# A change to a kernel

A Trainium2 kernel in Tile. Each change is traced through the code before it is run; then its result is given, and at the end why.

## The inputs

From the reference program:

~~~python
D_MODEL = 2048
BATCH = 1
SEQ = 256
DEPTH = 2
N_MIXERS = 2
N_MLA_LAYERS = (DEPTH + 1) // 2
N_GDN_LAYERS = DEPTH // 2
RMS_EPS = 1e-6
MLA_HEADS = 16
MLA_Q_RANK = 512
MLA_KV_RANK = 512
MLA_NOPE_DIM = 128
MLA_ROPE_DIM = 64
MLA_V_DIM = 128
MLA_QK_DIM = MLA_NOPE_DIM + MLA_ROPE_DIM
MLA_IN_DIM = MLA_Q_RANK + MLA_KV_RANK + MLA_ROPE_DIM
ROPE_THETA = 10000.0
Q_BLOCK = 128
GDN_QK_HEADS = 16
GDN_V_HEADS = 32
GDN_HEAD_DIM_K = 128
GDN_HEAD_DIM_V = 128
GDN_KEY_DIM = GDN_QK_HEADS * GDN_HEAD_DIM_K
GDN_VALUE_DIM = GDN_V_HEADS * GDN_HEAD_DIM_V
GDN_CONV_DIM = 2 * GDN_KEY_DIM + GDN_VALUE_DIM
GDN_IN_DIM = GDN_CONV_DIM + GDN_VALUE_DIM + 2 * GDN_V_HEADS
GDN_CONV = 4
GDN_CHUNK = 64
D_FF = 5632
FFN_CONV = 3
kernel_name = "hybrid_mla_gdn_convffn"
_drawn_inputs = setup_inputs
def setup_inputs(seed: int = 0) -> dict:
    key = jax.random.key(seed)
    ks = iter(jax.random.split(key, 32))
    def nrm(shape, scale):
        return jax.random.normal(next(ks), shape, jnp.float32) * scale
    def gain(shape):
        return 1.0 + nrm(shape, 0.02)
    D = D_MODEL
    x = jax.random.normal(next(ks), (BATCH, SEQ, D), jnp.float32)
    offs = jax.random.randint(next(ks), (BATCH, 1), 0, 1024, dtype=jnp.int32)
    positions = (jnp.arange(SEQ, dtype=jnp.int32)[None, :] + offs).astype(jnp.int32)
    nm, ng = N_MLA_LAYERS, N_GDN_LAYERS
    A = jax.random.uniform(next(ks), (ng, GDN_V_HEADS), jnp.float32, 1.0, 16.0)
    dt = jnp.exp(jax.random.uniform(next(ks), (ng, GDN_V_HEADS), jnp.float32,
                                    math.log(1e-3), math.log(0.1)))
    return {
        "x": x,
        "positions": positions,
        "mla_norm": gain((nm, D)),
        "mla_w_in": nrm((nm, D, MLA_IN_DIM), D ** -0.5),
        "mla_q_norm": gain((nm, MLA_Q_RANK)),
        "mla_kv_norm": gain((nm, MLA_KV_RANK)),
        "mla_w_uq": nrm((nm, MLA_Q_RANK, MLA_HEADS * MLA_QK_DIM), MLA_Q_RANK ** -0.5),
        "mla_w_ukv": nrm((nm, MLA_KV_RANK, MLA_HEADS * (MLA_NOPE_DIM + MLA_V_DIM)), MLA_KV_RANK ** -0.5),
        "mla_w_o": nrm((nm, MLA_HEADS * MLA_V_DIM, D), (MLA_HEADS * MLA_V_DIM) ** -0.5),
        "gdn_norm": gain((ng, D)),
        "gdn_w_in": nrm((ng, D, GDN_IN_DIM), D ** -0.5),
        "gdn_conv_w": nrm((ng, GDN_CONV, GDN_CONV_DIM), GDN_CONV ** -0.5),
        "gdn_a_log": jnp.log(A),
        "gdn_dt_bias": dt + jnp.log(-jnp.expm1(-dt)),
        "gdn_out_norm": gain((ng, GDN_HEAD_DIM_V)),
        "gdn_w_o": nrm((ng, GDN_VALUE_DIM, D), GDN_VALUE_DIM ** -0.5),
        "ffn_norm": gain((DEPTH, D)),
        "ffn_w_up": nrm((DEPTH, D, 2 * D_FF), D ** -0.5),
        "ffn_conv_w": nrm((DEPTH, FFN_CONV, 2 * D_FF), FFN_CONV ** -0.5),
        "ffn_conv_b": nrm((DEPTH, 2 * D_FF), 0.01),
        "ffn_w_down": nrm((DEPTH, D_FF, D), D_FF ** -0.5),
        "final_norm": gain((D,)),
    }
def setup_inputs(seed=0):
    import zlib
    import numpy as np
    out = dict(_drawn_inputs(seed))
    spreads = {}
    factors = {'mla_norm': 6.275,
     'mla_q_norm': 8.0,
     'mla_kv_norm': 7.813,
     'gdn_norm': 3.553,
     'gdn_out_norm': 19.327,
     'ffn_conv_b': 32.911,
     'final_norm': 7.635,
     'ffn_norm': 8.0}
    for name, (base, spread) in spreads.items():
        noise = np.random.default_rng([zlib.crc32(name.encode()), seed]).standard_normal(out[name].shape)
        drawn = base * np.exp(spread * noise) if base else spread * noise
        out[name] = __import__('jax').numpy.asarray(drawn.astype(out[name].dtype))
    for name, factor in factors.items():
        out[name] = (out[name] * factor).astype(out[name].dtype)
    return out
~~~

## The kernel

This version passes the check below. Parts that the changes do not touch are left out, as marked.

~~~python
import math
import numpy as np
import concourse.bacc as _bacc
import concourse.bass as bass
import concourse.tile as tile
from concourse import mybir
from concourse.bass_utils import run_bass_kernel_spmd
F32 = mybir.dt.float32
F32R = mybir.dt.float32r
I32 = mybir.dt.int32
AF = mybir.ActivationFunctionType
ALU = mybir.AluOpType
E = mybir.EngineType
ENGINES = {E.PE, E.Activation, E.DVE, E.Pool, E.SP}
AX = mybir.AxisListType
PSUM = bass.MemoryType.PSUM
DRAM = bass.MemoryType.DRAM
P = 128
T = 256
D = 2048
KD = D // P
EPS = 1e-6
MLA_H = 16
RANK = 512
NOPE = 128
ROPE = 64
QK = NOPE + ROPE
THETA = 10000.0
QKH = 16
VH = 32
KEY = 2048
VAL = 4096
CONV_DIM = 2 * KEY + VAL
DFF = 5632
NFT = 2 * DFF // P
NEG = -3.0e38
WB = 4
ORDER = "q0 v0 q1 z0 v1 q2 z1 v2 q3 o0 z2 v3 o1 q4 z3 v4 o2 q5 z4 v5 q6 o3 z5 q7 v6 o4 z6 v7 o5 z7 o6 o7"
V_MLA = 0
V_GDN = V_MLA + 16
V_FFN = V_GDN + 16
V_FIN = V_FFN + 32
V_QN = V_FIN + 16
V_KVN = V_QN + 4
V_ON = V_KVN + 4
V_FCW = V_ON + 1
V_FCB = V_FCW + 2 * 3 * NFT
V_GCW = V_FCB + 2 * NFT
V_ALOG = V_GCW + 4 * (CONV_DIM // P)
V_DTB = V_ALOG + 1
NV = V_DTB + 1
C_ID = 0
C_TRI = 128
C_REST = 256
C_CMASK = 384
C_FREQ = 512
C_SIGN = 513
C_AB = 514
NCONST = 515
def shape_consts():
    c = np.zeros((P, NCONST), np.float32)
    i = np.arange(P)
    c[:, C_ID:C_ID + P] = np.eye(P)
    c[:, C_TRI:C_TRI + P] = i[:, None] <= i[None, :]
    c[:, C_REST:C_REST + P] = i[:, None] > i[None, :]
    c[:, C_CMASK:C_CMASK + P] = np.where(i[None, :] <= i[:, None], 0.0, NEG)
    f = THETA ** (-np.arange(0, ROPE, 2, dtype=np.float64) / ROPE)
    c[:, C_FREQ] = f.astype(np.float32)[i % 32]
    c[:, C_SIGN] = np.where((i // 32) % 2 == 0, -1.0, 1.0)
    c[:, C_AB] = np.where(i < 96, -1.0, 1.0)
    return c
def bc(ap, pos, n):
    a = ap.unsqueeze(pos)
    s = list(a.shape)
    s[pos] = n
    return a.broadcast_to(s)
class Flow:
    def __init__(self, trunk):
        self.t = trunk
        self.steps, self.tasks, self.events = [], [], set()
        self.now = 0
        self.used = {"acc": 0, "m": 0}
    def step(self, load, products, opens=False, needs=None):
        self.steps.append([load, products, opens, needs, None])
    def banks(self, n):
        while self.used["m"] + n > 4:
            yield 1
        self.used["m"] += n
    def release(self, n, of="m"):
        self.used[of] -= n
    def mark(self, *e):
        self.events.add(e)
    def until(self, *e):
        while e not in self.events:
            yield 1
    def spawn(self, gen, wait=1):
        self.tasks.append([self.now + wait, gen])
    def run_tasks(self):
        for task in list(self.tasks):
            if task[0] <= self.now:
                r = next(task[1], None)
                if r is None:
                    self.tasks.remove(task)
                else:
                    task[0] = self.now + r
# ... lines 106 to 125 left out
class Trunk:
    def __init__(self, tc, d, pools):
        self.tc, self.nc, self.d = tc, tc.nc, d
        self.cp, self.wp, self.hp, self.sp, self.acc, self.mp, self.dp = pools
        self.uid = 0
    def n(self, s):
        self.uid += 1
        return f"{s}_{self.uid}"
    def misc(self):
        return self.mp.tile([P, 512], F32, tag="m", name=self.n("m"))
    def setup(self):
        nc, cp = self.nc, self.cp
        self.const = cp.tile([P, NCONST], F32, name="const")
        self.vec = cp.tile([P, NV], F32, name="vec")
        self.h = [self.hp.tile([P, 4, T], F32, name=f"h{g}", tag=f"h{g}") for g in range(4)]
# ... lines 141 to 147 left out
        for nm, v in (("d", 1.0 / D), ("r", 1.0 / RANK)):
            t = cp.tile([P, P], F32, name=f"ones_{nm}")
# ... lines 150 to 152 left out
        for i, v in enumerate((EPS,)):
            t = cp.tile([P, 1], F32, name=f"eps{i}")
            nc.gpsimd.memset(t, v)
            self.eps[v] = t
        t = cp.tile([P, 1], F32, name="warm")
        nc.scalar.activation(t, self.eps[EPS], AF.Identity)
        self.x2 = [self.hp.tile([P, 4, 2, T], F32R, name=f"x2{g}", tag=f"x2{g}") for g in range(4)]
    def weights(self, src, shape, views=None, split=None):
        return self.split(self.load(src, shape), split or shape, views)
    def load(self, src, shape):
        raw = self.wp.tile([P] + shape, F32, tag="raw", name=self.n("raw"), bufs=5)
        for part, sv in (src if isinstance(src, list) else [(slice(None), src)]):
            self.nc.sync.dma_start(raw[:, :, part], sv)
        return raw
    def split(self, raw, shape, views=None):
        nc = self.nc
        wh = self.wp.tile([P] + shape, F32R, tag="wh", name=self.n("wh"), bufs=WB)
        wl = self.wp.tile([P] + shape, F32R, tag="wl", name=self.n("wl"), bufs=WB)
        for dst, of in views or ((lambda t: t, lambda t: t),):
            nc.scalar.activation(dst(wh), of(raw), AF.Copy)
            nc.vector.tensor_tensor(dst(wl), of(raw), dst(wh).bitcast(F32), ALU.subtract)
        return wh, wl
    def chunk(self, w, r0, c0, nk=2, cols=512, views=None):
        return self.weights(w[r0:r0 + nk * P, c0:c0 + cols].rearrange("(k p) m -> p k m", p=P), [nk, cols], views)
    def mm3(self, ps, ws, xs, start, stop):
        wh, wl = ws
        xh, xl = xs
        mm = self.nc.tensor.matmul
        mm(ps, wh, xh, start=start, stop=False, skip_group_check=True)
        mm(ps, wh, xl, start=False, stop=False, skip_group_check=True)
        mm(ps, wl, xh, start=False, stop=stop, skip_group_check=True)
    def banks(self):
        return [self.acc.tile([P, 512], F32, tag="acc", name=self.n("acc")) for _ in range(2)]
    def columns(self, ps, wt, k0, first, last, xs, nk=2):
        wh, wl = wt
        for k in range(nk):
            xh, xl = xs(k0 + k)
            for n in range(4):
                c = slice(n * P, n * P + P)
                self.mm3(ps[n // 2][:, (n % 2) * T:(n % 2) * T + T],
                         (wh[:, k, c], wl[:, k, c]), (xh, xl),
                         first and k == 0 and n % 2 == 0, last and k == nk - 1)
    def wide(self, w, r0, c0, nk, x2, ps=None, last=True):
        mm = self.nc.tensor.matmul
        first = ps is None
        if first:
            ps = [(self.acc if n % 2 else self.mp).tile([P, 512], F32, tag="acc" if n % 2 else "m",
# ... lines 200 to 211 left out
    def x_of(self, k):
        x = self.x2[k // 4][:, k % 4]
        return x[:, 0, :], x[:, 1, :]
    def group_d(self, w, c0, before=None):
        ps = self.banks()
        self.rows(ps, w, 0, c0, KD, self.x_of, before=before)
        return ps
    def rows(self, ps, w, r0, c0, nk, xs, first=True, last=True, before=None):
        for k in range(0, nk, 2):
            if before:
                before(k)
            self.columns(ps, self.chunk(w, r0 + k * P, c0), k, first and k == 0, last and k == nk - 2, xs)
    def norm_begin(self):
        self.sq = self.sp.tile([P, T], F32, tag="sqacc", name=self.n("sqacc"))
    def split_scaled(self, hi, lo, src, w0, tiles):
        nc = self.nc
        for n in tiles:
            nc.scalar.activation(hi[:, n, :], src[:, n, :], AF.Identity, scale=self.vec[:, w0 + n:w0 + n + 1])
        for n in tiles:
            nc.vector.scalar_tensor_tensor(lo[:, n, :], src[:, n, :], self.vec[:, w0 + n:w0 + n + 1],
                                           hi[:, n, :].bitcast(F32), ALU.mult, ALU.subtract)
    def sumsq(self, dst, src, first):
        nc = self.nc
        s = self.sp.tile([P, 4, T], F32, tag="sq4", name=self.n("sq4"))
        nc.gpsimd.tensor_tensor(s, src, src, ALU.mult)
        nc.gpsimd.tensor_tensor(s[:, 0:2, :], s[:, 0:2, :], s[:, 2:4, :], ALU.add)
        if first:
            nc.gpsimd.tensor_tensor(dst, s[:, 0, :], s[:, 1, :], ALU.add)
        else:
            nc.gpsimd.tensor_tensor(s[:, 0, :], s[:, 0, :], s[:, 1, :], ALU.add)
            nc.gpsimd.tensor_tensor(dst, dst, s[:, 0, :], ALU.add)
    def norm_group(self, g, w0):
        self.split_scaled(self.x2[g][:, :, 0, :], self.x2[g][:, :, 1, :], self.h[g], w0 + 4 * g, range(4))
        self.sumsq(self.sq, self.h[g], g == 0)
    def rsqrt(self, dst, sq, ones, eps):
        n = sq.free_size()
        ps = self.misc()
        self.nc.tensor.matmul(ps[:, :n], self.ones[ones], sq, start=True, stop=True)
        self.nc.scalar.activation(dst, ps[:, :n], AF.Sqrt, bias=self.eps[eps])
        self.nc.vector.reciprocal(dst, dst)
    def norm_end(self):
        if self.sq is None:
            return
        self.rstd = self.sp.tile([P, T], F32, tag="rstd", name=self.n("rstd"), bufs=2)
        self.rsqrt(self.rstd, self.sq, "d", EPS)
        self.sq = None
    def residual(self, g, ps):
        for b in range(2):
            hv = self.h[g][:, 2 * b:2 * b + 2, :]
            self.nc.vector.tensor_tensor(hv, ps[b].rearrange("p (n t) -> p n t", t=T), hv, ALU.add)
    def rope_tables(self, pool):
        nc, c = self.nc, self.const
        pi = self.sp.tile([P, T], I32, tag="ropet", name="pos_i", bufs=2)
        nc.gpsimd.dma_start(pi, self.d["positions"].broadcast_to([P, T]))
        a = self.sp.tile([P, T], F32, tag="ropes", name="ang", bufs=2)
        k = self.sp.tile([P, T], F32, tag="ropet", name="angk", bufs=2)
# ... lines 268 to 281 left out
        self.cos = pool.tile([P, T], F32, name="cos")
        self.sin = pool.tile([P, T], F32, name="sin")
# ... lines 284 to 289 left out
    def rope(self, dst, x):
        nc = self.nc
        s = self.sp.tile([P, T], F32, tag="ropes", name=self.n("ropes"), bufs=2)
        t = self.sp.tile([P, T], F32, tag="ropet", name=self.n("ropet"), bufs=2)
        for a, b in ((0, 1), (1, 0), (2, 3), (3, 2)):
            nc.scalar.activation(s[32 * a:32 * a + 32, :], x[32 * b:32 * b + 32, :], AF.Copy)
        nc.vector.tensor_tensor(t, x, self.cos, ALU.mult)
        nc.gpsimd.tensor_tensor(s, s, self.sin, ALU.mult)
        nc.gpsimd.tensor_tensor(dst, t, s, ALU.add)
    def latent(self, ps, w0, nm):
        nc = self.nc
        c = self.mla.tile([P, 4, T], F32, tag="lat", name=f"lat_{nm}")
        hi = self.mla.tile([P, 4, T], F32R, name=f"lath_{nm}")
        lo = self.mla.tile([P, 4, T], F32R, name=f"latl_{nm}")
# ... lines 304 to 306 left out
        s = self.mla.tile([P, T], F32, tag="latsq", name=self.n("latsq"))
        self.sumsq(s, c, True)
        r = self.mla.tile([P, T], F32, tag="latr", name=self.n("latr"))
# ... lines 310 to 318 left out
        ps = self.banks()
# ... lines 320 to 330 left out
        ps = self.banks()
# ... lines 332 to 347 left out
    def attention(self, b):
# ... lines 349 to 352 left out
        scale = QK ** -0.5
        mask = self.const[:, C_CMASK:C_CMASK + P]
        s0 = self.mla.tile([P, 4, P], F32, tag="s0", name=f"s0_{b}")
        s1 = self.mla.tile([P, 4, T], F32, tag="s1", name=f"s1_{b}")
        def score(dst, hh, qs, ke):
            mm(dst, qn[:, hh, qs], kn[:, hh, 0:ke], start=True, stop=False)
            mm(dst, qr[:, hh // 2, qs], kr[:, hh % 2, 0:ke], start=False, stop=True)
        ps = self.misc()
# ... lines 361 to 370 left out
        st = self.mla.tile([P, 2, 4], F32, tag="smax", name=f"smax_{b}")
        z = self.mla.tile([P, 2, 4], F32, tag="ssum", name=f"ssum_{b}")
# ... lines 373 to 380 left out
        pt = self.mla.tile([P, 4, 3, P], F32, tag="pt", name=f"pt_{b}")
        for j, src in enumerate((s0, s1[:, :, 0:P], s1[:, :, P:T])):
# ... lines 383 to 386 left out
        oh = self.mla.tile([P, 4, T], F32R, tag="oh", name=f"oh_{b}", bufs=2)
        ol = self.mla.tile([P, 4, T], F32R, tag="ol", name=f"ol_{b}", bufs=2)
# ... lines 389 to 399 left out
    def mla_out(self, b, o, final):
        for g in range(4):
            ps = self.banks()
            self.rows(ps, self.d["mla_w_o"], b * 512, g * 512, 4, o)
            self.residual(g, ps)
            if final is not None:
                self.norm_group(g, final)
    def mla_layer(self, pool):
# ... lines 408 to 410 left out
        def arrive(k):
            g, n = k // 4, k % 4
            self.load_x(g, n)
            self.split_scaled(self.x2[g][:, :, 0, :], self.x2[g][:, :, 1, :], self.h[g], V_MLA + 4 * g, range(n, n + 2))
            if n == 2:
                self.sumsq(self.sq, self.h[g], g == 0)
# ... lines 417 to 424 left out
        ps = self.misc()
# ... lines 426 to 431 left out
        krx = pool.tile([P, T], F32, name="krx")
        krr = pool.tile([P, T], F32, name="krr")
        self.kr = pool.tile([P, 2, T], F32, name="kr")
# ... lines 435 to 439 left out
        for nm, shape in (("qn", [4, T]), ("qr", [2, T]), ("kn", [4, T]), ("v", [2, 4, P])):
            setattr(self, nm, [pool.tile([P] + shape, F32, name=f"{nm}{i}") for i in range(2)])
        def heads(b):
            for pr in range(2):
                self.mla_q(b, pr)
            for pr in range(2):
                self.mla_kv(b, pr)
# ... lines 447 to 456 left out
    def ffn_conv(self, layer, ps, tile0):
        nc = self.nc
        u = self.ffn.tile([P, 4, T + 2], F32, tag="u", name=self.n("u"), bufs=2)
        self.norm_end()
        c = self.ffn.tile([P, 4, T], F32, tag="conv", name=self.n("conv"), bufs=4)
# ... lines 462 to 473 left out
    def ffn_pair(self, layer, j):
        nc = self.nc
        w = self.d["ffn_w_up"][layer]
        x2 = lambda k: self.x2[k // 4][:, k % 4]
        g = self.ffn_conv(layer, self.wide(w, 0, j * 512, KD, x2), 4 * j)
        nc.scalar.activation(g, g, AF.Silu)
        u = self.ffn_conv(layer, self.wide(w, 0, DFF + j * 512, KD, x2), DFF // P + 4 * j)
        nc.vector.tensor_tensor(u, u, g, ALU.mult)
        a = self.ffn.tile([P, 4, 2, T], F32R, tag="a", name=self.n("a"), bufs=6)
        nc.scalar.activation(a[:, :, 0, :], u, AF.Copy)
        nc.vector.tensor_tensor(a[:, :, 1, :], u, a[:, :, 0, :].bitcast(F32), ALU.subtract)
        return a
    def ffn_down(self, layer, j0, acts, final):
        w = self.d["ffn_w_down"][layer]
        n = len(acts)
        for g in range(4):
            ps = None
            for i, a in enumerate(acts):
                ps = self.wide(w, (j0 + i) * 512, g * 512, 4, lambda k: a[:, k], ps, i == n - 1)
            for i in range(4):
                for half in (0, T):
                    self.nc.vector.tensor_tensor(self.h[g][:, i, :], ps[i][:, half:half + T], self.h[g][:, i, :], ALU.add)
            if final is not None:
                final(g)
    def ffn_layer(self, layer, pool, final):
        self.ffn = pool
        self.ffn_down(layer, 0, [self.ffn_pair(layer, j) for j in range(5)], None)
        acts = [self.ffn_pair(layer, j) for j in range(5, 11)]
        self.norm_begin()
        self.ffn_down(layer, 5, acts, final)
# ... lines 504 to 507 left out
        ps = self.misc()
# ... lines 509 to 518 left out
    def gdn_gates(self, ps):
# ... lines 520 to 522 left out
        tl = lambda i: self.sp.tile([P, T], F32, tag=("ropes", "ropet")[i % 2], name=f"gate{i}", bufs=2)
# ... lines 524 to 531 left out
        al = self.g.tile([P, 1], F32, name="al")
# ... lines 533 to 549 left out
        gt = self.g.tile([P, 2, 64], F32, name="gt")
        yield from self.f.banks(1)
        ps = self.misc()
# ... lines 553 to 560 left out
        ps = self.misc()
        row = self.sp.tile([VH, T], F32, tag="ropes", name="grow", bufs=2)
# ... lines 563 to 568 left out
        for b in range(2):
            v.tensor_scalar(self.cneg[:, 2 * b, :], ps[:, b * VH:b * VH + VH], -1.0, None, ALU.mult)
            v.tensor_tensor(self.cb[:, b, :], ps[:, b * VH:b * VH + VH], gt[:, b, 0:VH], ALU.add)
        v.tensor_copy(self.cneg[:, 1, :], ps[:, 64:64 + VH])
        nc.gpsimd.dma_start(self.grow, row)
        self.f.release(1)
        self.f.mark("gates")
    def gdn_conv(self, ps, tiles, dst):
        nc = self.nc
        yield from self.f.until("rstd")
        self.u_at = (self.u_at + 1) % 2
        u = self.us[self.u_at]
        for b in range(2):
            nc.vector.tensor_tensor(u[:, 2 * b:2 * b + 2, 3:], ps[b].rearrange("p (n t) -> p n t", t=T),
                                    bc(self.rstd, 1, 2), ALU.mult)
        self.f.release(2, "acc")
        yield 1
        for n in range(4):
            w = lambda i: self.vec[:, V_GCW + i * (CONV_DIM // P) + tiles[n]:][:, 0:1]
            nc.scalar.activation(dst[:, n, :], u[:, n, 3:T + 3], AF.Identity, scale=w(3))
            for i in (2, 1, 0):
                nc.vector.scalar_tensor_tensor(dst[:, n, :], u[:, n, i:T + i], w(i), dst[:, n, :], ALU.mult, ALU.add)
            yield 1
        yield 1
        nc.scalar.activation(dst, dst, AF.Silu)
        yield 1
    def gdn_decays(self, b):
        nc = self.nc
        hs = slice(4 * b, 4 * b + 4)
        at = self.g.tile([P, 4, 3, P], F32, tag="at", name=f"at_{b}", bufs=2)
        nl = self.g.tile([P, 4, 2, P], F32, tag="nl", name=f"nl_{b}", bufs=2)
        self.at[b], self.nl[b] = at, nl
        src = self.grow[hs, :].partition_broadcast(P)
        nc.sync.dma_start(at[:, :, 0:2, :].rearrange("p h c i -> p h (c i)"), src)
        nc.sync.dma_start(at[:, :, 2, :], src[:, :, P:T])
        nc.sync.dma_start(nl.rearrange("p h c i -> p h (c i)"), src)
        nc.gpsimd.tensor_tensor(at, at, bc(self.cneg[:, :, hs].rearrange("p c h -> p h c"), 3, P), ALU.add)
        for c in (0, 2):
            nc.gpsimd.affine_select(at[:, :, c, :], at[:, :, c, :], pattern=[[0, 4], [1, P]], base=0,
                                    channel_multiplier=-1, compare_op=ALU.is_ge, fill=-1.0e4)
        nc.gpsimd.tensor_tensor(nl, bc(self.cb[:, :, hs].rearrange("p c h -> p h c"), 3, P), nl, ALU.subtract)
        nc.gpsimd.affine_select(nl, nl, pattern=[[0, 4], [0, 2], [-1, P]], base=0,
                                channel_multiplier=1, compare_op=ALU.is_gt, fill=-1.0e4)
    def gdn_exps(self, b):
        self.nc.scalar.activation(self.at[b], self.at[b], AF.Exp)
        self.nc.scalar.activation(self.nl[b], self.nl[b], AF.Exp)
        self.f.mark("dec", b)
    def gdn_qk(self, b, ps):
        nc = self.nc
        mm = nc.tensor.matmul
        qk = self.g.tile([P, 4, T], F32, tag="qk", name=f"qk_{b}")
        yield from self.gdn_conv(ps, [2 * b, 2 * b + 1, QKH + 2 * b, QKH + 2 * b + 1], qk)
        yield from self.f.until("dec", b)
        at, nl = self.at[b], self.nl[b]
        hs4 = slice(4 * b, 4 * b + 4)
        p21 = self.g.tile([P, 4, P], F32, tag="p21", name=f"p21_{b}", bufs=2)
        sm = self.g.tile([P, 4, 2, 2], F32, tag="sm", name=f"sm_{b}", bufs=2)
        bk = self.g.tile([P, 2, 2, 4], F32, tag="bk", name=f"bk_{b}", bufs=2)
        dk, dq, rk2, rk = (sm[:, i].rearrange("p e c -> p (e c)") for i in range(4))
        self.p21[b], self.bk[b], self.eq[b] = p21, bk, sm[:, 1]
        def grams(e):
            q, k = qk[:, e, :], qk[:, 2 + e, :]
            kk, kq = self.misc(), self.misc()
            for ps, m in ((kk, k), (kq, q)):
                mm(ps[:, 0:T], k[:, 0:P], m, start=True, stop=True)
                mm(ps[:, T:T + P], k[:, P:T], m[:, P:T], start=True, stop=True)
            for c, ps in enumerate((kk, kq)):
                mm(ps[:, 3 * P:4 * P], q[:, c * P:c * P + P], q[:, c * P:c * P + P], start=True, stop=True)
            return kk, kq
        def norms(e, kk, kq):
            hs, es = slice(2 * e, 2 * e + 2), slice(2 * e, 2 * e + 2)
            junk = self.g.tile([P, P], F32, tag="junk", name=f"junk_{b}_{e}")
            for dst, ps, c in ((dk[:, 2 * e:], kk, 0), (dk[:, 2 * e + 1:], kk, 2), (dq[:, 2 * e:], kk, 3),
                               (dq[:, 2 * e + 1:], kq, 3)):
                nc.vector.scalar_tensor_tensor(junk, ps[:, c * P:c * P + P], 1.0, self.ident, ALU.mult, ALU.mult,
                                               accum_out=dst[:, 0:1])
            nc.vector.tensor_scalar(rk2[:, es], dk[:, es], -1.0, -1e-6, ALU.mult, ALU.add)
            nc.vector.reciprocal(rk2[:, es], rk2[:, es])
            for c in range(2):
                nc.vector.scalar_tensor_tensor(nl[:, hs, c, :], bc(kk[:, 2 * c * P:2 * c * P + P], 1, 2),
                                               rk2[:, 2 * e + c:2 * e + c + 1], nl[:, hs, c, :], ALU.mult, ALU.mult)
        def weigh(e, kk, kq):
            hs = slice(2 * e, 2 * e + 2)
            nc.vector.tensor_tensor(p21[:, hs, :], bc(kk[:, P:2 * P], 1, 2), at[:, hs, 1, :], ALU.mult)
            nc.vector.tensor_tensor(at[:, hs].rearrange("p h c i -> p h (c i)"), bc(kq[:, 0:3 * P], 1, 2),
                                    at[:, hs].rearrange("p h c i -> p h (c i)"), ALU.mult)
        yield from self.f.banks(2)
        ps = grams(0)
        yield 1
        norms(0, *ps)
        weigh(0, *ps)
        self.f.release(2)
        yield from self.f.banks(2)
        ps = grams(1)
        yield 1
        norms(1, *ps)
        nc.scalar.activation(rk, rk2, AF.Sqrt, scale=-1.0)
        self.f.mark("sys", b)
        weigh(1, *ps)
        self.f.release(2)
        yield 1
        for i, r in ((0, 3), (1, 2)):
            nc.vector.tensor_tensor(bk[:, i].rearrange("p c (e h) -> p c e h", h=2),
                                    self.beta[:, :, hs4].rearrange("p c (e h) -> p c e h", h=2),
                                    bc(sm[:, r].rearrange("p e c -> p c e"), 3, 2), ALU.mult)
        nc.vector.tensor_scalar(dq, dq, 128 * EPS, 128 * EPS * 1e-6, ALU.mult, ALU.add)
        self.f.mark("kk", b)
    def gdn_decay_line(self):
        yield from self.f.until("gates")
        for b in range(VH // 4):
            if b > 1:
                yield from self.f.until("o", b - 2)
                yield 1
            self.gdn_decays(b)
            self.decays_done += 1
            yield 5
            self.gdn_exps(b)
    def gdn_inverse_line(self):
        for b in range(VH // 4):
            yield from self.f.until("sys", b)
            yield 1
            yield from self.gdn_invert(b)
            yield 2
            self.f.mark("inv", b)
    def gdn_invert(self, b):
        nc = self.nc
        e = nc.gpsimd
        nl = self.nl[b]
        n = self.decays_done
        dr = [self.dp.tile([4, 8, 32, 32], F32, tag=f"inv{i}", name=f"inv{i}_{b}", bufs=2) for i in range(2)]
        t = self.g.tile([32, 32, 32], F32, tag="ti", name=f"ti_{b}")
        tmp = self.g.tile([32, 256], F32, tag="tmp", name=f"tmp_{b}")
        for a in range(4):
            s = slice(32 * a, 32 * a + 32)
            nc.sync.dma_start(dr[0][a].rearrange("s i j -> i s j"), nl[s, :, :, s].rearrange("p h c j -> p (h c) j"))
        nc.sync.dma_start(t, dr[0].rearrange("a s i j -> (a s) i j"))
        e.memset(t.rearrange("p i j -> p (i j)")[:, 0:1024:33], 1.0)
        for i in range(1, 31):
            m = 31 - i
            tv = tmp[:, 0:m * i].rearrange("p (r c) -> p r c", c=i)
            e.tensor_tensor(tv, t[:, i + 1:, i:i + 1].broadcast_to([32, m, i]),
                            t[:, i:i + 1, 0:i].broadcast_to([32, m, i]), ALU.mult)
            e.tensor_tensor(t[:, i + 1:, 0:i], t[:, i + 1:, 0:i], tv, ALU.add)
            if i in (8, 16):
                yield 6
        e.dma_start(dr[1].rearrange("a s i j -> (a s) i j"), t)
        yield 6 + 3 * (self.decays_done - n)
        if b:
            yield from self.f.until("merge", b - 1)
        for a in range(4):
            nc.sync.dma_start(self.tl[32 * a:32 * a + 32, :, 32 * (a % 2):32 * (a % 2) + 32], dr[1][a].rearrange("s i j -> i s j"))
    def gdn_merge(self, b):
        nc = self.nc
        mm = nc.tensor.matmul
        ut, tl = self.ut, self.tl
        nl = self.nl[b].rearrange("p h c j -> p (h c) j")
        quad = [slice(32 * a, 32 * a + 32) for a in range(4)]
        for a, c in enumerate(quad):
            nc.vector.transpose(ut[c, :, c], tl[c, :, quad[a % 2]])
        yield 1
        y = self.g.tile([P, 8, 64], F32, tag="y", name=f"y_{b}")
        yield from self.f.banks(1)
        p1 = self.misc()
        for lo in (0, 64):
            a, c = slice(lo, lo + 32), slice(lo + 32, lo + 64)
            for s in range(8):
                mm(p1[a, s * 32:s * 32 + 32], nl[c, s, a], ut[c, s, c], start=True, stop=True)
        yield 1
        for lo in (0, 64):
            a = slice(lo, lo + 32)
            nc.vector.tensor_copy(y[a, :, 0:32], p1[a, 0:256].rearrange("p (s j) -> p s j", j=32))
        self.f.release(1)
        yield 1
        yield from self.f.banks(1)
        p2 = self.misc()
        for lo in (0, 64):
            a = slice(lo, lo + 32)
            for s in range(8):
                mm(p2[a, s * 32:s * 32 + 32], tl[a, s, 0:32], y[a, s, 0:32], start=True, stop=True)
        yield 1
        for lo in (0, 64):
            a, c = slice(lo, lo + 32), slice(lo + 32, lo + 64)
            nc.vector.tensor_copy(ut[a, :, c], p2[a, 0:256].rearrange("p (s j) -> p s j", j=32))
        self.f.release(1)
        nc.vector.transpose(tl[quad[1], :, quad[0]], ut[quad[0], :, quad[1]])
        yield 1
        yield from self.f.banks(1)
        p4 = self.misc()
        lo, hi = slice(0, 64), slice(64, P)
        v = lambda ps: ps[lo, :].rearrange("p (s j) -> p s j", j=64)
        for s in range(8):
            mm(v(p4)[:, s, :], nl[hi, s, lo], ut[hi, s, hi], start=True, stop=True)
        yield 1
        nc.vector.tensor_copy(y[lo], v(p4))
        self.f.release(1)
        yield 1
        yield from self.f.banks(1)
        p5 = self.misc()
        for s in range(8):
            mm(v(p5)[:, s, :], tl[lo, s, :], y[lo, s, :], start=True, stop=True)
        self.f.mark("merge", b)
        yield 1
        nc.vector.tensor_copy(ut[lo, :, hi], v(p5))
        self.f.release(1)
        yield 1
    def gdn_heads(self, b):
        nc = self.nc
        mm = nc.tensor.matmul
        f = self.f
        yield from f.until("inv", b)
        yield 1
        yield from self.gdn_merge(b)
        yield from f.until("x", b)
        yield 1
        x, at = self.x[b], self.at[b]
        hv = lambda ps: ps.rearrange("p (h c) -> p h c", c=P)
        def solve(t):
            ps = self.misc()
            for h in range(4):
                mm(hv(ps)[:, h, :], self.ut[:, 2 * h + t, :], x[:, t, h, :], start=True, stop=True)
            return ps
        yield from f.banks(1)
        ps = solve(0)
# ... lines 792 to 796 left out
        ps = self.misc()
# ... lines 798 to 800 left out
        t = self.g.tile([P, 4, P], F32, tag="x1", name=f"x1_{b}")
        nc.vector.tensor_tensor(t, hv(ps), bc(self.bk[b][:, 1, 1, :], 2, P), ALU.mult)
        f.release(1)
        nc.vector.tensor_tensor(x[:, 1], x[:, 1], t, ALU.add)
        yield 1
        yield from f.banks(1)
        ps = solve(1)
        yield 1
        nc.scalar.activation(x[:, 1], hv(ps), AF.Copy)
        f.release(1)
        while self.z_end[b] > f.now + 3:
            yield 1
        yield 1
        s = self.g.tile([P, 2, 4], F32, tag="os", name=f"os_{b}")
        r = self.g.tile([P, 2, 4], F32, tag="or", name=f"or_{b}")
# ... lines 816 to 825 left out
        junk = self.g.tile([P, P], F32, tag="osq", name=f"osq_{b}")
# ... lines 827 to 830 left out
        for t in range(2):
            nc.vector.scalar_tensor_tensor(r[:, t, :].rearrange("p (e h) -> p e h", h=2),
                                           s[:, t, :].rearrange("p (e h) -> p e h", h=2), 1.0 / 128,
                                           bc(self.eq[b][:, :, t], 2, 2), ALU.mult, ALU.add)
        nc.scalar.activation(r, r, AF.Sqrt)
        yield 1
        nc.vector.reciprocal(r, r)
        yield from f.until("z", b)
        z = self.z[b]
        for t in range(2):
# ... lines 841 to 844 left out
            if t == 0:
                yield 1
        yield 1
        oh = self.g.tile([P, 4, T], F32R, tag="oh", name=f"gh_{b}", bufs=2)
        ol = self.g.tile([P, 4, T], F32R, tag="ol", name=f"gl_{b}", bufs=2)
        w = self.vec[:, V_ON:V_ON + 1]
        for pr in range(2):
# ... lines 852 to 860 left out
            nc.scalar.activation(oh[:, hs, :], pv, AF.Identity, scale=w)
            nc.vector.scalar_tensor_tensor(ol[:, hs, :], pv, w, oh[:, hs, :].bitcast(F32), ALU.mult, ALU.subtract)
            f.release(1)
        self.go[b] = oh, ol
        f.mark("y", b)
    def gdn_v(self, b, ps):
        nc = self.nc
        f = self.f
        vt = self.g.tile([P, 4, T], F32, tag="vt", name=f"vt_{b}")
        yield from self.gdn_conv(ps, [2 * QKH + 4 * b + n for n in range(4)], vt)
        yield from f.until("kk", b)
        if b:
            yield from f.until("o", b - 1)
        x = self.g.tile([P, 2, 4, P], F32, tag="x", name=f"x_{b}")
        self.x[b] = x
        for t in range(2):
            yield from f.banks(1)
            ps = self.misc()
            for n in range(4):
                nc.tensor.transpose(ps[:, n * P:n * P + P], vt[:, n, t * P:t * P + P], self.ident)
            yield 1
            nc.vector.tensor_tensor(x[:, t], ps.rearrange("p (n c) -> p n c", c=P),
                                    bc(self.bk[b][:, 0, t, :], 2, P), ALU.mult)
            f.release(1)
        f.mark("x", b)
    def gdn_z(self, b, ps):
        if b:
            yield from self.f.until("y", b - 1)
        z = self.g.tile([P, 2, 4, P], F32, tag="z", name=f"z_{b}")
        for t in range(2):
            self.nc.scalar.activation(z[:, t].rearrange("p h c -> p (h c)"), ps[t], AF.Silu, scale=self.rcol[:, t:t + 1])
        self.z[b] = z
        self.f.release(2, "acc")
        self.f.mark("z", b)
        return
        yield
    def gdn_residual(self, g, ps, final):
        self.residual(g, ps)
        self.f.release(2, "acc")
        if final is not None:
            if g == 0:
                self.norm_begin()
            self.norm_group(g, final)
        return
        yield
    def gdn_layer(self, pool):
        nc = self.nc
        mm = nc.tensor.matmul
        self.g = pool
        self.decays_done = 0
        self.us = [pool.tile([P, 4, T + 3], F32, name=f"us{i}") for i in range(2)]
        self.u_at = 0
        for u in self.us:
            nc.gpsimd.memset(u[:, :, 0:3], 0.0)
        self.ut = pool.tile([P, 8, P], F32, name="ut")
        self.tl = pool.tile([P, 8, 64], F32, name="tl")
        for t in (self.ut, self.tl):
            nc.gpsimd.memset(t, 0.0)
        self.rcol = pool.tile([P, 2], F32, name="rcol")
        self.beta = pool.tile([P, 2, VH], F32, name="beta")
        self.cneg = pool.tile([P, 3, VH], F32, name="cneg")
        self.cb = pool.tile([P, 2, VH], F32, name="cb")
        self.grow = self.dp.tile([VH, T], F32, name="grow_dram")
        self.rstd = self.sp.tile([P, T], F32, tag="rstd", name="rstd_gdn", bufs=2)
        nb = VH // 4
        for nm in ("at", "nl", "p21", "bk", "eq", "x", "z", "go", "z_end"):
            setattr(self, nm, {})
        f = self.f = Flow(self)
        sq, self.sq = self.sq, None
        w_in, w_o = self.d["gdn_w_in"], self.d["gdn_w_o"]
        rows = lambda w, r, n, c0, c: w[r * P:r * P + n * P, c0:c0 + c].rearrange("(k p) m -> p k m", p=P)
        def products(n, k, xs, start, stop):
            def go(wh, wl):
                if start:
                    n["ps"] = self.banks()
                self.columns(n["ps"], (wh, wl), k, start, stop, xs)
                if stop:
                    f.spawn(n["end"](n["ps"]))
            return go
        def qk(b):
            n = {"end": lambda ps: self.gdn_qk(b, ps)}
            for k in range(0, KD, 2):
                def load(k=k):
                    r = rows(w_in, k, 2, 0, 2 * KEY)
                    return self.load([(slice(i * 256, i * 256 + 256), r[:, :, i * KEY + b * 256:i * KEY + b * 256 + 256])
                                      for i in range(2)], [2, 512])
                f.step(load, products(n, k, self.x_of, k == 0, k == KD - 2), k == 0)
                if b == 0 and k >= KD - 6 and k < KD - 2:
                    gates((k - KD + 6) * 4)
        gate = {}
        def gates(k0):
            def go(wh, wl):
                if k0 == 0:
                    f.used["m"] += 1
                    gate["ps"] = self.misc()
                for k in range(8):
                    self.mm3(gate["ps"][:, 0:T], (wh[:, k, :], wl[:, k, :]), self.x_of(k0 + k), k0 + k == 0, k0 + k == KD - 1)
                if k0:
                    f.spawn(self.gdn_gates(gate["ps"]))
            f.step(lambda: self.load(rows(w_in, k0, 8, CONV_DIM + VAL - 64, P), [8, P]), go)
        def v(b):
            n = {"end": lambda ps: self.gdn_v(b, ps)}
            for k in range(0, KD, 2):
                f.step(lambda k=k: self.load(rows(w_in, k, 2, 2 * KEY + b * 512, 512), [2, 512]),
                       products(n, k, self.x_of, k == 0, k == KD - 2), k == 0)
        def z(b):
            n = {}
            for k in range(0, KD, 2):
                def go(wh, wl, k=k):
                    if k == 0:
                        n["ps"] = self.banks()
                    ps = n["ps"]
                    for kk in range(2):
                        xh, xl = self.x_of(k + kk)
                        for t in range(2):
                            s = slice(t * P, t * P + P)
                            mm(ps[t], xh[:, s], wh[:, kk, :], start=k + kk == 0, stop=False)
                            mm(ps[t], xh[:, s], wl[:, kk, :], start=False, stop=False)
                            mm(ps[t], xl[:, s], wh[:, kk, :], start=False, stop=k + kk == KD - 1)
                    if k == KD - 2:
                        f.spawn(self.gdn_z(b, ps))
                f.step(lambda k=k: self.load(rows(w_in, k, 2, CONV_DIM + b * 512, 512), [2, 512]), go, k == 0)
            self.z_end[b] = len(f.steps)
        def out(b):
            xs = lambda k: (self.go[b][0][:, k, :], self.go[b][1][:, k, :])
            for g in range(4):
                n = {"end": lambda ps, g=g: self.gdn_residual(g, ps, V_FFN + 16 if b == nb - 1 else None)}
                for k in (0, 2):
                    def go(wh, wl, k=k, n=n):
                        products(n, k, xs, k == 0, k == 2)(wh, wl)
                    f.step(lambda k=k, g=g: self.load(rows(w_o, 4 * b + k, 2, g * 512, 512), [2, 512]), go, k == 0, ("y", b))
        for part in ORDER.split():
            {"q": qk, "v": v, "z": z, "o": out}[part[0]](int(part[1]))
        f.spawn(self.gdn_norms(sq), 0)
        f.spawn(self.gdn_decay_line(), 1)
# ... lines 996 to 999 left out
    def final_group(self, g):
        nc = self.nc
        if g == 0:
            self.y = [self.hp.tile([P, 4, T], F32, name=f"y{i}", tag=f"x2{i}") for i in range(4)]
            self.last_sq = self.sp.tile([P, 4, T], F32, tag="sq4", name="last_sq")
            self.r_last = self.sp.tile([P, 2], F32, tag="rlast", name="rlast")
# ... lines 1006 to 1014 left out
    def finish(self):
        nc = self.nc
        ps = self.misc()
# ... lines 1018 to 1024 left out
        ps = self.misc()
# ... lines 1026 to 1028 left out
        rc = self.sp.tile([P, T], F32, tag="rstd", name="rstd_last", bufs=2)
# ... lines 1030 to 1039 left out
        for n in range(4):
# ... lines 1041 to 1043 left out
            if n % 2:
                self.store(11 + n, self.y[3][:, n - 1:n + 1, :])
    def store(self, n, src):
        r = n * P
        self.nc.sync.dma_start(self.d["out"][r:r + src.shape[1] * P, :].rearrange("(c p) t -> p c t", p=P), src)
def body(tc, d):
    from contextlib import ExitStack
    with ExitStack() as es:
        pool = lambda name, bufs=1, **kw: es.enter_context(tc.tile_pool(name=name, bufs=bufs, **kw))
# ... lines 1053 to 1056 left out
        with tc.tile_pool(name="mla", bufs=1) as mp:
            t.mla_layer(mp)
        with tc.tile_pool(name="ffn0", bufs=1) as fp:
            t.ffn_layer(0, fp, lambda g: t.norm_group(g, V_GDN))
        with tc.tile_pool(name="gdn", bufs=1) as gp:
            with tc.manual_schedule(engines=ENGINES):
                t.gdn_layer(gp)
        with tc.tile_pool(name="ffn1", bufs=1) as fp:
# ... lines 1065 to 1084 left out
def kernel(**inputs):
    ins = layout(inputs)
    nc = _bacc.Bacc("TRN2", target_bir_lowering=False, num_devices=1)
    d = {k: nc.dram_tensor(f"in_{k}_dram", v.shape, mybir.dt.from_np(v.dtype), kind="ExternalInput").ap()
         for k, v in ins.items()}
    d["out"] = nc.dram_tensor("out_0_dram", (D, T), F32, kind="ExternalOutput").ap()
    with tile.TileContext(nc, schedule_with_timeline_sim=True) as tc:
        body(tc, d)
    r = run_bass_kernel_spmd(nc, [{f"in_{k}_dram": v for k, v in ins.items()}], core_ids=[0])
    return np.ascontiguousarray(r.results[0]["out_0_dram"].T)[None]
~~~

## The check

Each version is built for the chip and then run in the instruction-level simulator with its race detector on. The run must end, and the outputs must be finite and agree with the reference within bounds. A version can fail by a data race, a semaphore race, a deadlock, NaN or inf, wrong values, a read of memory that it has not written, or a refusal by the build. The simulator fills memory that was never written with NaN and refuses most reads of bytes that still belong to an earlier tile. Tile gives a tile its slot at its first write; tiles of one tag take their slots in the order in which the code first writes them, while other ready work may be reordered; a deadlock over slots is found when the kernel is built.

## Change 1, to the kernel above

~~~diff
--- before.py
+++ after.py
@@ -35,7 +35,7 @@
 NFT = 2 * DFF // P
 NEG = -3.0e38
 WB = 4
-ORDER = "q0 v0 q1 z0 v1 q2 z1 v2 q3 o0 z2 v3 o1 q4 z3 v4 o2 q5 z4 v5 q6 o3 z5 q7 v6 o4 z6 v7 o5 z7 o6 o7"
+ORDER = "q0 v0 q1 z0 v1 q2 z1 v2 q3 o0 z2 v3 q4 o1 z3 v4 q5 o2 z4 v5 q6 o3 q7 z5 v6 v7 o4 z6 o5 z7 o6 o7"
 V_MLA = 0
 V_GDN = V_MLA + 16
 V_FFN = V_GDN + 16
@@ -573,52 +573,62 @@
         nc.gpsimd.dma_start(self.grow, row)
         self.f.release(1)
         self.f.mark("gates")
-    def gdn_conv(self, ps, tiles, dst):
+    def gdn_conv(self, ps, tiles, nm, after):
         nc = self.nc
         yield from self.f.until("rstd")
-        self.u_at = (self.u_at + 1) % 2
-        u = self.us[self.u_at]
+        while not self.us:
+            yield 1
+        u = self.us.pop(0)
         for b in range(2):
             nc.vector.tensor_tensor(u[:, 2 * b:2 * b + 2, 3:], ps[b].rearrange("p (n t) -> p n t", t=T),
                                     bc(self.rstd, 1, 2), ALU.mult)
         self.f.release(2, "acc")
         yield 1
+        yield from self.f.until(*after)
+        dst = self.g.tile([P, 4, T], F32, tag=nm, name=self.n(nm))
         for n in range(4):
             w = lambda i: self.vec[:, V_GCW + i * (CONV_DIM // P) + tiles[n]:][:, 0:1]
             nc.scalar.activation(dst[:, n, :], u[:, n, 3:T + 3], AF.Identity, scale=w(3))
             for i in (2, 1, 0):
                 nc.vector.scalar_tensor_tensor(dst[:, n, :], u[:, n, i:T + i], w(i), dst[:, n, :], ALU.mult, ALU.add)
             yield 1
+        self.us.append(u)
         yield 1
         nc.scalar.activation(dst, dst, AF.Silu)
         yield 1
+        return dst
     def gdn_decays(self, b):
         nc = self.nc
-        hs = slice(4 * b, 4 * b + 4)
-        at = self.g.tile([P, 4, 3, P], F32, tag="at", name=f"at_{b}", bufs=2)
+        at = self.g.tile([P, 4, 3, P], F32, tag="at", name=f"at_{b}", bufs=3)
         nl = self.g.tile([P, 4, 2, P], F32, tag="nl", name=f"nl_{b}", bufs=2)
         self.at[b], self.nl[b] = at, nl
-        src = self.grow[hs, :].partition_broadcast(P)
+        src = self.grow[4 * b:4 * b + 4, :].partition_broadcast(P)
         nc.sync.dma_start(at[:, :, 0:2, :].rearrange("p h c i -> p h (c i)"), src)
         nc.sync.dma_start(at[:, :, 2, :], src[:, :, P:T])
         nc.sync.dma_start(nl.rearrange("p h c i -> p h (c i)"), src)
-        nc.gpsimd.tensor_tensor(at, at, bc(self.cneg[:, :, hs].rearrange("p c h -> p h c"), 3, P), ALU.add)
+        yield 2
+        for h in range(4):
+            for c in range(3):
+                nc.scalar.activation(at[:, h, c, :], at[:, h, c, :], AF.Exp, bias=self.cneg[:, c, 4 * b + h:4 * b + h + 1])
+            for c in range(2):
+                nc.scalar.activation(nl[:, h, c, :], nl[:, h, c, :], AF.Exp, bias=self.cb[:, c, 4 * b + h:4 * b + h + 1],
+                                     scale=-1.0)
+            if h % 2:
+                yield 1
         for c in (0, 2):
             nc.gpsimd.affine_select(at[:, :, c, :], at[:, :, c, :], pattern=[[0, 4], [1, P]], base=0,
-                                    channel_multiplier=-1, compare_op=ALU.is_ge, fill=-1.0e4)
-        nc.gpsimd.tensor_tensor(nl, bc(self.cb[:, :, hs].rearrange("p c h -> p h c"), 3, P), nl, ALU.subtract)
+                                    channel_multiplier=-1, compare_op=ALU.is_ge, fill=0.0)
         nc.gpsimd.affine_select(nl, nl, pattern=[[0, 4], [0, 2], [-1, P]], base=0,
-                                channel_multiplier=1, compare_op=ALU.is_gt, fill=-1.0e4)
-    def gdn_exps(self, b):
-        self.nc.scalar.activation(self.at[b], self.at[b], AF.Exp)
-        self.nc.scalar.activation(self.nl[b], self.nl[b], AF.Exp)
+                                channel_multiplier=1, compare_op=ALU.is_gt, fill=0.0)
+        self.decays_done += 1
+        yield 2
         self.f.mark("dec", b)
     def gdn_qk(self, b, ps):
         nc = self.nc
         mm = nc.tensor.matmul
-        qk = self.g.tile([P, 4, T], F32, tag="qk", name=f"qk_{b}")
-        yield from self.gdn_conv(ps, [2 * b, 2 * b + 1, QKH + 2 * b, QKH + 2 * b + 1], qk)
+        qk = yield from self.gdn_conv(ps, [2 * b, 2 * b + 1, QKH + 2 * b, QKH + 2 * b + 1], "qk", ("kk", b - 1))
         yield from self.f.until("dec", b)
+        yield from self.f.until("r", b - 2)
         at, nl = self.at[b], self.nl[b]
         hs4 = slice(4 * b, 4 * b + 4)
         p21 = self.g.tile([P, 4, P], F32, tag="p21", name=f"p21_{b}", bufs=2)
@@ -662,10 +672,11 @@
         ps = grams(1)
         yield 1
         norms(1, *ps)
-        nc.scalar.activation(rk, rk2, AF.Sqrt, scale=-1.0)
         self.f.mark("sys", b)
         weigh(1, *ps)
         self.f.release(2)
+        yield 1
+        nc.scalar.activation(rk, rk2, AF.Sqrt, scale=-1.0)
         yield 1
         for i, r in ((0, 3), (1, 2)):
             nc.vector.tensor_tensor(bk[:, i].rearrange("p c (e h) -> p c e h", h=2),
@@ -676,13 +687,10 @@
     def gdn_decay_line(self):
         yield from self.f.until("gates")
         for b in range(VH // 4):
-            if b > 1:
-                yield from self.f.until("o", b - 2)
-                yield 1
-            self.gdn_decays(b)
-            self.decays_done += 1
-            yield 5
-            self.gdn_exps(b)
+            yield from self.f.until("o", b - 3)
+            yield from self.f.until("merge", b - 2)
+            yield 1
+            yield from self.gdn_decays(b)
     def gdn_inverse_line(self):
         for b in range(VH // 4):
             yield from self.f.until("sys", b)
@@ -696,7 +704,7 @@
         nl = self.nl[b]
         n = self.decays_done
         dr = [self.dp.tile([4, 8, 32, 32], F32, tag=f"inv{i}", name=f"inv{i}_{b}", bufs=2) for i in range(2)]
-        t = self.g.tile([32, 32, 32], F32, tag="ti", name=f"ti_{b}")
+        t = self.sp.tile([32, 32, 32], F32, tag="sq4", name=f"ti_{b}")
         tmp = self.g.tile([32, 256], F32, tag="tmp", name=f"tmp_{b}")
         for a in range(4):
             s = slice(32 * a, 32 * a + 32)
@@ -712,9 +720,8 @@
             if i in (8, 16):
                 yield 6
         e.dma_start(dr[1].rearrange("a s i j -> (a s) i j"), t)
-        yield 6 + 3 * (self.decays_done - n)
-        if b:
-            yield from self.f.until("merge", b - 1)
+        yield 6 + self.decays_done - n
+        yield from self.f.until("merge", b - 1)
         for a in range(4):
             nc.sync.dma_start(self.tl[32 * a:32 * a + 32, :, 32 * (a % 2):32 * (a % 2) + 32], dr[1][a].rearrange("s i j -> i s j"))
     def gdn_merge(self, b):
@@ -726,7 +733,7 @@
         for a, c in enumerate(quad):
             nc.vector.transpose(ut[c, :, c], tl[c, :, quad[a % 2]])
         yield 1
-        y = self.g.tile([P, 8, 64], F32, tag="y", name=f"y_{b}")
+        y = self.g.tile([P, 8, 64], F32, tag="x1", name=f"y_{b}")
         yield from self.f.banks(1)
         p1 = self.misc()
         for lo in (0, 64):
@@ -777,6 +784,7 @@
         f = self.f
         yield from f.until("inv", b)
         yield 1
+        yield from f.until("solved", b - 1)
         yield from self.gdn_merge(b)
         yield from f.until("x", b)
         yield 1
@@ -805,6 +813,7 @@
         yield 1
         yield from f.banks(1)
         ps = solve(1)
+        f.mark("solved", b)
         yield 1
         nc.scalar.activation(x[:, 1], hv(ps), AF.Copy)
         f.release(1)
@@ -833,6 +842,7 @@
                                            s[:, t, :].rearrange("p (e h) -> p e h", h=2), 1.0 / 128,
                                            bc(self.eq[b][:, :, t], 2, 2), ALU.mult, ALU.add)
         nc.scalar.activation(r, r, AF.Sqrt)
+        f.mark("r", b)
         yield 1
         nc.vector.reciprocal(r, r)
         yield from f.until("z", b)
@@ -845,6 +855,7 @@
             if t == 0:
                 yield 1
         yield 1
+        yield from f.until("out", b - 2)
         oh = self.g.tile([P, 4, T], F32R, tag="oh", name=f"gh_{b}", bufs=2)
         ol = self.g.tile([P, 4, T], F32R, tag="ol", name=f"gl_{b}", bufs=2)
         w = self.vec[:, V_ON:V_ON + 1]
@@ -866,12 +877,10 @@
     def gdn_v(self, b, ps):
         nc = self.nc
         f = self.f
-        vt = self.g.tile([P, 4, T], F32, tag="vt", name=f"vt_{b}")
-        yield from self.gdn_conv(ps, [2 * QKH + 4 * b + n for n in range(4)], vt)
+        vt = yield from self.gdn_conv(ps, [2 * QKH + 4 * b + n for n in range(4)], "vt", ("x", b - 1))
         yield from f.until("kk", b)
-        if b:
-            yield from f.until("o", b - 1)
-        x = self.g.tile([P, 2, 4, P], F32, tag="x", name=f"x_{b}")
+        yield from f.until("o", b - 2)
+        x = self.g.tile([P, 2, 4, P], F32, tag="x", name=f"x_{b}", bufs=2)
         self.x[b] = x
         for t in range(2):
             yield from f.banks(1)
@@ -884,8 +893,7 @@
             f.release(1)
         f.mark("x", b)
     def gdn_z(self, b, ps):
-        if b:
-            yield from self.f.until("y", b - 1)
+        yield from self.f.until("y", b - 1)
         z = self.g.tile([P, 2, 4, P], F32, tag="z", name=f"z_{b}")
         for t in range(2):
             self.nc.scalar.activation(z[:, t].rearrange("p h c -> p (h c)"), ps[t], AF.Silu, scale=self.rcol[:, t:t + 1])
@@ -909,7 +917,6 @@
         self.g = pool
         self.decays_done = 0
         self.us = [pool.tile([P, 4, T + 3], F32, name=f"us{i}") for i in range(2)]
-        self.u_at = 0
         for u in self.us:
             nc.gpsimd.memset(u[:, :, 0:3], 0.0)
         self.ut = pool.tile([P, 8, P], F32, name="ut")
@@ -926,6 +933,10 @@
         for nm in ("at", "nl", "p21", "bk", "eq", "x", "z", "go", "z_end"):
             setattr(self, nm, {})
         f = self.f = Flow(self)
+        for e in ("kk", "x", "o", "merge", "solved", "r", "y", "out"):
+            f.mark(e, -1)
+            f.mark(e, -2)
+            f.mark(e, -3)
         sq, self.sq = self.sq, None
         w_in, w_o = self.d["gdn_w_in"], self.d["gdn_w_o"]
         rows = lambda w, r, n, c0, c: w[r * P:r * P + n * P, c0:c0 + c].rearrange("(k p) m -> p k m", p=P)
@@ -986,8 +997,10 @@
             for g in range(4):
                 n = {"end": lambda ps, g=g: self.gdn_residual(g, ps, V_FFN + 16 if b == nb - 1 else None)}
                 for k in (0, 2):
-                    def go(wh, wl, k=k, n=n):
+                    def go(wh, wl, k=k, g=g, n=n):
                         products(n, k, xs, k == 0, k == 2)(wh, wl)
+                        if g == 3 and k == 2:
+                            f.mark("out", b)
                     f.step(lambda k=k, g=g: self.load(rows(w_o, 4 * b + k, 2, g * 512, 512), [2, 512]), go, k == 0, ("y", b))
         for part in ORDER.split():
             {"q": qk, "v": v, "z": z, "o": out}[part[0]](int(part[1]))
~~~

### Trace

1. The hunks, in order.
- `ORDER`: q4, q5, q7 and v7 move earlier.
- `gdn_conv`: `self.us` becomes a free list; `dst` is allocated after `until(*after)` and returned.
- `gdn_decays`: `at` gets `bufs=3`; the GpSimd add and subtract become `bias=` and `scale=` of per-block Exp; Exp now comes before `affine_select`, which fills 0.0.
- `gdn_qk`: new hold `("r", b - 2)`; the Sqrt into `rk` moves after `weigh(1)`.
- `gdn_decay_line`: holds on `("o", b - 3)` and `("merge", b - 2)`.
- `gdn_invert`: `t` moves to pool `sp`, tag `sq4`; shorter yield.
- `gdn_merge`: `y` takes tag `x1`.
- `gdn_heads`: marks `solved` and `r`; holds on `("solved", b - 1)` and `("out", b - 2)`.
- `gdn_v`: `x` gets `bufs=2` and holds on `("o", b - 2)`.
- `gdn_z`, `gdn_layer`: `if b:` replaced by marks at -1, -2, -3; `out` is marked at g=3, k=2.

2. Values entering Exp. With G the cumulative gate, the decay needs exp(G_i - G_p) for column i at or after partition p. `at` is loaded from `src`, the row of `grow` broadcast over partitions, and `cneg[:, 2 * b, :]` is `ps * -1.0`. So blocks c=0 and c=2 hold grow[i] plus the negated value of partition p. The mask `pattern=[[0, 4], [1, P]]`, `channel_multiplier=-1`, `is_ge` keeps i - p >= 0. For a falling G the kept triangle has an argument at most 0 and the dropped triangle has the mirror argument, at least 0. For `nl` the argument is `cb - nl`, kept where p - j > 0, with its G difference of the opposite sign in the dropped triangle. The lines that form the cumulative sum in `gdn_gates` are left out; the antisymmetry of a difference of one sequence follows from the printed lines.

3. What the old order did. The passing code ran `affine_select(..., fill=-1.0e4)` first and `gdn_exps` afterwards, so Exp saw only kept arguments or -1e4. The new code runs `nc.scalar.activation(at[:, h, c, :], at[:, h, c, :], AF.Exp, bias=...)` on the whole 128 × 128 block, and the selects follow the `for h` loop. Does a dropped argument exceed ln(3.4e38) = 88.7?

4. Size of the gate. In a gated delta layer g = -A · softplus(a + dt_bias); the reference formula is not printed, but the inputs fit it. A is uniform in [1, 16]. dt lies in [1e-3, 0.1], so dt_bias lies between about -6.9 and -2.3. The projection a has unit-variance normed input times `gdn_norm`, scaled by 3.553, against weights of scale D^-0.5, so its deviation is about 3.55.
- dt_bias = -4.6: the mean of max(0, a - 4.6) is 3.55·φ(1.3) - 4.6·Q(1.3) = 0.61 - 0.45 = 0.16, and softplus lies above it, near 0.2. With A = 8.5 this is 1.7 per token and about 215 over 127 tokens.
- dt_bias = -2.3, A = 16: about 0.6·16 = 10 per token, above 1000 over a block.
- dt_bias = -6.9, A = 1: about 0.04 per token, 5 over a block, no overflow.

A middling head crosses 88.7 at a distance near 52 tokens, inside the 128-wide block. Among 32 heads many overflow, and probably one among heads 0 to 3 of b=0. The true Exp result at the corner p=127, i=0 of `at[:, h, 0, :]` exceeds the fp32 range.

5. What the overflow becomes. The Trainium skill, in "ScalarE activation tables: per-element evaluation and per-set limits", states that an input at or above the high threshold selects a saturation cubic; it does not say which value Exp's holds. An fp32 evaluation of exp(215) gives +inf, which is written into `at` and `nl`. Does it spread? The next reader is `affine_select` with `fill=0.0`, which covers c in (0, 2) of `at` and both blocks of `nl`, and it replaces the dropped entries instead of multiplying them. Block c=1 is unmasked in both versions, with the same argument `grow + cneg[:, 1, :]`, so its Exp input is unchanged. The multiplies in `norms` and `weigh` come after `until("dec", b)`, which is marked after the selects. The inf therefore does not reach the output, but it is written by the activation and then read by GpSimd as an input operand: an inf on the way.

6. Operands. `bias=self.cneg[:, c, 4 * b + h:4 * b + h + 1]` is a [128, 1] fp32 SBUF pointer; b=7, h=3 gives column 31 of 32. `cneg` and `cb` are written in `gdn_gates` before `mark("gates")`, and `gdn_decay_line` opens with `until("gates")`. With `scale=-1.0` the argument is cb - nl, as before. Legal and written.

7. Slots of `at`, `nl`, `x`, `oh`.
- `nl` has 2 slots: b=2 needs `nl_0` free. Its last readers are the `p4` matmuls, which precede `mark("merge", b)`; the hold is `("merge", 0)`.
- `at` has 3 slots: b=3 holds on `("o", 0)`. The mark `o` lies in left-out lines of `gdn_heads`.
- `x` has 2 slots with `("o", b - 2)`: b=7 follows `o` 5.
- `oh`, `ol`: b=2 holds on `("out", 0)`, marked after the last `products` of o0.
- `sm` has 2 slots; `eq[b]` is last read just before `mark("r", b)`, and `gdn_qk` holds on `("r", b - 2)` ahead of the allocation.

Each hold matches its slot count.

8. Shared tags. `y` under `x1`: [P, 8, 64] fp32 is 2048 bytes and [P, 4, P] is 2048 bytes. The last read of `y_b` is the `p5` matmul, before `x1_b` is written; the last read of `x1_b` is `tensor_tensor(x[:, 1], x[:, 1], t, ALU.add)`, before `mark("solved", b)`, which gates merge b+1. The same hold keeps the transposes into `ut` behind `solve(1)`. `t` under `sq4`: 4096 bytes, equal to `s` in `sumsq`. The other user in this layer is `norm_group` at b=7, after `("y", 7)`, when `ti_7` has been stored.

9. Free list and holds. `u` is popped, written at columns 3 onward, and appended only after the four conv trips are issued; columns 0:3 keep their memset. Can both `u` be held for ever? q(b) holds one until `("kk", b - 1)`, v(b) until `("x", b - 1)`. In the tail q6, q7, v6, v7: `kk` 6 needs `dec` 6 and `r` 4; `dec` 6 needs `o` 3 and `merge` 4; none needs a `u` beyond v4, which is issued earlier. `y` 5 needs `out` 3, and o3 precedes it; z6 holds two acc banks until `y` 5, which needs no later step. `run` is left out, so its handling of `opens` and `needs` is not traced. No cycle shows in the printed lines.

10. Space. Per partition: `at` +6144, `x` +4096, `ti` -4096, `y` -2048, net +4096 bytes. The total cannot be formed from the printed lines.

11. Weighing. The slot and event holds close on printed lines; a refusal for 4 KiB more, or a build-time deadlock from left-out lines, is possible and would come first, but nothing printed shows it. The overflow of Exp depends only on the inputs and occurs on every schedule, most likely already in `gdn_decays(0)`. The later select removes it from the results, which leaves room for a pass if only final values are examined. The forecast is that the run fails on the inf written by the unmasked Exp into `at` and `nl`.

Verdict before the run: it produces NaN or inf (chance of passing: 30 in 100).

### Result

The version produced NaN or inf.

~~~text
NonfiniteError: dt.float32@at_0_10697_set:[[1536, 128], [1, 128]]_acted has 2232 nonfinite elements, 13.623046875%
~~~

## Trying a fix

Steps 3 to 5 found it: 2232 of 16384 elements, 13.623046875%, are nonfinite in one 128 x 128 block of `at_0` (row 1536 = 4·3·128). The repair must mask before Exp, with fills that the new `bias=` and `scale=-1.0` still send to zero; `nl` has the same slip.

~~~diff
--- before.py
+++ after.py
@@ -607,4 +607,9 @@
         nc.sync.dma_start(at[:, :, 2, :], src[:, :, P:T])
         nc.sync.dma_start(nl.rearrange("p h c i -> p h (c i)"), src)
+        for c in (0, 2):
+            nc.gpsimd.affine_select(at[:, :, c, :], at[:, :, c, :], pattern=[[0, 4], [1, P]], base=0,
+                                    channel_multiplier=-1, compare_op=ALU.is_ge, fill=-1.0e6)
+        nc.gpsimd.affine_select(nl, nl, pattern=[[0, 4], [0, 2], [-1, P]], base=0,
+                                channel_multiplier=1, compare_op=ALU.is_gt, fill=1.0e6)
         yield 2
         for h in range(4):
@@ -616,9 +621,4 @@
             if h % 2:
                 yield 1
-        for c in (0, 2):
-            nc.gpsimd.affine_select(at[:, :, c, :], at[:, :, c, :], pattern=[[0, 4], [1, P]], base=0,
-                                    channel_multiplier=-1, compare_op=ALU.is_ge, fill=0.0)
-        nc.gpsimd.affine_select(nl, nl, pattern=[[0, 4], [0, 2], [-1, P]], base=0,
-                                channel_multiplier=1, compare_op=ALU.is_gt, fill=0.0)
         self.decays_done += 1
         yield 2
~~~

Dropped entries enter Exp near -1e6, in `nl` through `scale=-1.0` applied to +1e6, and come out as zero; gates summed over 256 tokens stay far below 1e6 in size. Kept arguments are unchanged. No tile, byte or event is added, and the selects are issued earlier, behind the same DMAs. The remaining risk is a fault of the new holds or shared slots that the first stop hid; the printed lines show none. Chance of passing: 85 in 100.

The patched version passed the check.

The pass confirms that, with the masks before Exp, the check meets no non-finite output in `at` or `nl` and finds no second fault behind the first; the message named only `at_0`, so the same slip in `nl` is read from the code. The patched version was not run on a chip. The patch cures the fault and adds no hold. It gives up only the change's order, Exp before the selects; the other parts stay. That the gate sums lie far below 1e6 rests on left-out lines of `gdn_gates`.

## Why change 1 failed

The deciding rule comes from the message: a non-finite activation output stops the run, whatever overwrites it later. The original kernel was protected by `fill=-1.0e4` ahead of `gdn_exps`.

By the code only the checker objects: the 0.0 fill replaces those entries before `mark("dec", b)` releases any multiply; on a chip this is not run.

The trace in hindsight. The trace's forecast was right. Steps 3 to 5 decided it: unmasked Exp overflowing in `gdn_decays(0)`.

Step 4's softplus estimates are low: "about 0.04 per token, 5 over a block" recomputes to about 0.07 and 9; "near 0.2" to about 0.25, so the middling head has about 2.1 per token and crosses 88.7 near 42 tokens, not 52; "about 0.6·16 = 10" to about 0.7·16 = 11. The conclusion stands. That step rested on an assumed gate formula, since the lines in `gdn_gates` are left out; steps 7 and 9 rested on the unseen mark `o` and on `run`.

The failing run settles step 11's doubts: the build accepted the extra 4096 bytes and found no slot deadlock, and the check fires on the activation's output, not only on final values. The patched version, which keeps `ORDER`, the holds and the shared tags of the change, ran to the end and passed, so they hold in the simulator. The trace named no second fault, and none showed.

To carry over. When a change moves a triangular mask from before an Exp to after it, bound the argument in the dropped triangle from the input scales. A decay difference that is negative where kept is positive where dropped, and above 88.7 the fp32 result overflows before the mask replaces it.
